# A change to a kernel

A Trainium2 kernel in raw Bass. Each change is traced through the code before it is run; then its result is given, and at the end why.

## The inputs

From the reference program:

~~~python
D_MODEL = 1024
BATCH = 1
SEQ = 256
DEPTH = 2
DEC_BATCH = 8
DEC_SEQ = 8
PAST_LEN = 2048
PAGE_SIZE = 128
POOL_GROUPS = 4
POOL_GROUP_DIM = 128
POOL_WIDTH = POOL_GROUPS * POOL_GROUP_DIM
POOL_WINDOWS = (2, 4, 8, 16)
POOL_BUF = max(POOL_WINDOWS) - 1
POOL_OUT_GROUP = D_MODEL // POOL_GROUPS
CONV_WIDTH = 512
CONV_KERNEL = 31
CONV_BUF = CONV_KERNEL - 1
DN_HEADS = 4
DN_DK = 128
DN_DV = 128
DN_QK = DN_HEADS * DN_DK
DN_V = DN_HEADS * DN_DV
QKV_WIDTH = 2 * DN_QK + DN_V
SHORT_KERNEL = 4
SHORT_BUF = SHORT_KERNEL - 1
CHUNK = 64
N_BRANCH = 3
POOL_OFF = 0
CONV_A_OFF = POOL_OFF + POOL_WIDTH
CONV_B_OFF = CONV_A_OFF + CONV_WIDTH
QKV_OFF = CONV_B_OFF + CONV_WIDTH
Z_OFF = QKV_OFF + QKV_WIDTH
DNA_OFF = Z_OFF + DN_V
DNB_OFF = DNA_OFF + DN_HEADS
GATE_OFF = DNB_OFF + DN_HEADS
IN_COLS = GATE_OFF + N_BRANCH * D_MODEL
D_FF = 2816
N_EXPERTS = 8
TOP_K = 2
D_FF_EXPERT = 1408
N_DENSE = (DEPTH + 1) // 2
N_MOE = DEPTH // 2
DEEPNORM_ALPHA = (2 * DEPTH) ** 0.25
~~~

The reference program's inputs, by name, type and shape:

~~~text
x_prompt: float32 [1, 256, 1024]
x_sample: float32 [8, 8, 1024]
state_pool: float32 [2, 8, 15, 512]
state_conv: float32 [2, 8, 30, 512]
state_qkv_conv: float32 [2, 8, 3, 1536]
state_delta: float32 [2, 8, 4, 128, 128]
w_in: float32 [2, 1024, 6664]
w_pool: float32 [2, 4, 128, 256]
pool_scale: float32 [2, 1024]
w_dw: float32 [2, 31, 512]
b_dw: float32 [2, 512]
conv_ln_g: float32 [2, 512]
conv_ln_b: float32 [2, 512]
w_conv_out: float32 [2, 512, 1024]
w_short: float32 [2, 4, 1536]
a_log: float32 [2, 4]
dt_bias: float32 [2, 4]
dn_norm_g: float32 [2, 128]
w_dn_out: float32 [2, 512, 1024]
w_out: float32 [2, 1024, 1024]
ln1_g: float32 [2, 1024]
ln1_b: float32 [2, 1024]
ffn_wg: float32 [1, 1024, 2816]
ffn_wu: float32 [1, 1024, 2816]
ffn_wd: float32 [1, 2816, 1024]
w_router: float32 [1, 1024, 8]
b_router: float32 [1, 8]
moe_wg: float32 [1, 8, 1024, 1408]
moe_wu: float32 [1, 8, 1024, 1408]
moe_wd: float32 [1, 8, 1408, 1024]
ln2_g: float32 [2, 1024]
ln2_b: float32 [2, 1024]
~~~

## The kernel

This version passes the check below. Parts that the changes do not touch are left out, as marked.

~~~python
import numpy as np
DEPTH, D, SEQ, NSEQ, TS = 2, 1024, 256, 8, 8
T = SEQ + NSEQ * TS
KT = D // 128
H = 4
CK, SK_, PB = 31, 4, 15
CB, SB = CK - 1, SK_ - 1
FT = 11
NE = 8
CAP = 128
ALPHA = (2 * DEPTH) ** 0.25
CHUNK = 64
# ... lines 13 to 17 left out
N_QKV, N_AB, N_POOL, N_Z, N_G, N_YP, N_YC, N_YD, N_WO = 12, 8, 4, 4, 24, 1, 4, 4, 8
# ... lines 19 to 23 left out
U_YC = U_YP + N_YP
U_YD = U_YC + N_YC
U_WO = U_YD + N_YD
# ... lines 27 to 43 left out
NPAR = _at
# ... lines 45 to 53 left out
def build(nc, io):
# ... lines 55 to 60 left out
    with ctx:
# ... lines 62 to 87 left out
        (cxp, cxs, pxp, pxs, E1) = lay(EXT, ("cxp", [128, H, CB + SEQ], f32), ("cxs", [128, H, NSEQ, CB + TS], f32),
                                       ("pxp", [128, H, PB + SEQ], f32), ("pxs", [128, H, NSEQ, PB + TS], f32))
        (Ss, E2) = lay(EXT, ("Ss", [128, H, NSEQ, 128], f32))
        (qxp, qxs, qh, qT, kT, vT, Z, S, oT, tp, ts, TEMP) = lay(
            max(E1, E2), ("qxp", [128, 2, SB + SEQ], f32), ("qxs", [128, 2, NSEQ, SB + TS], f32),
            ("qh", [128, 12, NSEQ, SB], f32),
            ("qT", [128, H, T], f32), ("kT", [128, H, T], f32), ("vT", [128, H, T], f32), ("Z", [128, H, T], f32),
            ("S", [128, H, 128], f32), ("oT", [128, H, T], f32),
            ("tp", [128, 12, SB], f32), ("ts", [128, 12, NSEQ, SB], f32))
        (NT, YY, vb, kb, eg, aT, decT, dif, cacc, XX, T1, NN, kd, yb, E3) = lay(
            TEMP, *[(n, [128, H, 128], f32) for n in ("NT", "YY", "vb", "kb", "eg", "aT", "decT")],
            ("dif", [128, H, T], f32),
            ("cacc", [128, H, T], f32), *[(n, [128, H, 128], f32) for n in ("XX", "T1", "NN", "kd")],
            ("yb", [128, 2, T], f32))
        gb, dec, uu, wT, vn, tt = XX, YY, XX, T1, NN, yb
        (vblk, _) = lay(E3 - size([1, 2, T]) - 4 * size([1, H, 128]), ("vblk", [64, NSEQ, 128], f32))
# ... lines 104 to 107 left out
        (Hh, Hl, acc, gbc, sg, hf, E6) = lay(HT, ("Hh", [128, FT, T], f32r), ("Hl", [128, FT, T], f32r),
                                             ("acc", [128, KT, T], f32), ("gbc", [128, NE, T], f32),
                                             ("sg", [128, 2, T], f32), ("hf", [128, 2, T], f32))
# ... lines 111 to 123 left out
        def sem(name):
            return ctx.enter_context(nc.semaphore(name))
        def C(name, rows=128):
            o, w = CON[name]
            return con[0:rows, o:o + w]
        def ones(rows=128, n=128):
            return C("ones", rows).broadcast_to([rows, n])
        def picked(i):
            o, _ = CON["pick"]
            return con[:, o + 7 - i:o + 15 - i]
        def spread(i):
            return C("ident", 8)[:, i:i + 1].broadcast_to([8, 128])
        def P(l, name, i=0):
            o, _ = PAR[name]
            return par[:, l, o + i:o + i + 1]
        def over(ap, n):
# ... lines 140 to 146 stand in the diff
        hist_zero, vch, ach = sem("hist_zero"), sem("vch"), sem("ach")
        qc_done, qt_done, qs_done, sqr_done = sem("qc_done"), sem("qt_done"), sem("qs_done"), sem("sqr_done")
        ssq_done, nrm_root, nrm_inv = sem("ssq_done"), sem("nrm_root"), sem("nrm_inv")
        tails_done = sem("tails_done")
# ... lines 151 to 157 stand in the diff
        yp_done, mix_done = sem("yp_done"), sem("mix_done")
        dmm, d_act, d_dve = sem("dmm"), sem("d_act"), sem("d_dve")
        gb_made, dif_made, kdec_made, eg_made = sem("gb_made"), sem("dif_made"), sem("kdec_made"), sem("eg_made")
        arg_made, dec_made, xy0_made = sem("arg_made"), sem("dec_made"), sem("xy0_made")
        s_zero, rms_sq, rms_sum, rms_inv, o_made = sem("s_zero"), sem("rms_sq"), sem("rms_sum"), sem("rms_inv"), sem("o_made")
        vblk_made = sem("vblk_made")
        fraw_in = [sem(f"fraw_in{i}") for i in range(5)]
        f_hi, f_lo, f_done = sem("f_hi"), sem("f_lo"), sem("f_done")
        f_silu, f_uev, f_dev, f_h = sem("f_silu"), sem("f_uev"), sem("f_dev"), sem("f_h")
        f_hhi, f_hlo, acc_init = sem("f_hhi"), sem("f_hlo"), sem("acc_init")
# ... lines 168 to 218 left out
        def number(l, t, name):
            return l * len(PROD) + [(a, b) for a, b, _ in PROD].index((t, name))
# ... lines 221 to 223 left out
        def read(l, t, name):
            return consumed(number(l, t, name))
        def dbank(j):
            return PS[4 + j % 4]
        SPL, NSPL = {"d": 0, "c": 4, "o": 8, "m": 12, "x1": 20, "x2": 28}, 36
        def split(l, name, i):
            return 8 + l * NSPL + SPL[name] + i + 1
        def x_split(l):
            return 8 if l == 0 else split(l - 1, "x2", 7)
# ... lines 233 to 238 stand in the diff
            return (conv_dve, l * PTAP + i + 1) if i < PTAP else (tap_added, tap_at(l, i, CK - 1))
        def tap_at(l, i, k):
            return (l * (4 - PTAP) + i - PTAP) * CK + k + 1
# ... lines 242 to 274 left out
        STEPS = []
        def whole(u):
            return [("part", (u, p)) for p in range(4)] + [("unit", u)]
        for u in range(N_QKV):
            STEPS += whole(u) + [("qconv", u)]
            STEPS += [("qact", u - 1)] if u else []
            STEPS += [("ssq", u - 2)] if 2 <= u < 10 else []
            STEPS += [("ab", 0)] if u == 3 else []
            STEPS += [("root", 0)] if u == 10 else []
# ... lines 284 to 292 stand in the diff
        STEPS += [("qact", 11)] + fill[:8]
        fill = fill[8:]
# ... lines 295 to 302 left out
        def ready(s):
            if s[0] == "pool":
                return ("unit", U_POOL + s[1][0]) in STEPS
            return s[1][1] > 0 or ("glu", s[1][0]) in STEPS
        CHAIN = [(t, n) for t, n, _ in PROD if n != "rs" and not (t == 2 and n[0] in "bs")]
        total, done = sum(weight(n) for _, n in CHAIN), 0.0
        early = sum(weight(n) for t, n in CHAIN if t < 2)
# ... lines 310 to 317 stand in the diff
                    STEPS += [todo.pop(0)]
        assert not fill and not taps and not ptaps
        STEPS += [("delta", (2, "rs"))] + whole(U_YD - 2)
        for i in range(H):
# ... lines 322 to 337 stand in the diff
                    m, c = divmod(n - 3, NB)
                    sp.wait_ge(w_lo, m * NU + min(2 * c + 2, NU))
                w = min(2, NU - 2 * b)
                sp.dma_start(raw[:, n % 3, 0:w, :], io["w_mix"][l, :, 2 * b:2 * b + w, :]).then_inc(raw_in[n % 3], 16)
            def load_experts(l):
                lo, hi = e_range(l)
                with sp.Fori(lo, hi) as e:
                    for i in range(FU):
                        sp.wait_ge(f_lo, e * FU + (i + 1))
                        k = KT if i < 2 * FT else FT
                        if l == 0:
                            o = i * UNIT if i < 2 * FT else 2 * FT * UNIT + (i - 2 * FT) * FUNIT
                            src = io["w_ffn"][bass.ds(e, 1), :, o:o + k * 128].rearrange("e p n -> p (e n)")
                            dst = fraw[:, i % 5, 0:k * 128]
                        else:
                            w = io["w_moe"][bass.ds(e - lo, 1)].rearrange("e p n -> p (e n)")
                            if i < 2 * FT:
                                o, n, c = (i % 2) * MG * FUNIT, FUNIT, i // 2
                            else:
                                o, n, c = (MG + MU) * FUNIT, D, i - 2 * FT
# ... lines 358 to 370 stand in the diff
                    if b == (U_G + 20) // 2:
                        sp.wait_ge(glu_done, 4 * (l + 1))
                        sp.wait_ge(*evicted(l, U_Z))
                        sp.wait_ge(tails_done, 12 * (l + 1))
                        for dst, src in ((io["o_conv_p"][l], cxp[:, :, SEQ:]), (io["o_conv_s"][l], cxs[:, :, :, :]),
                                         (io["o_pool_p"][l], pxp[:, :, SEQ:]), (io["o_pool_s"][l], pxs[:, :, :, :]),
                                         (io["o_qkv_p"][l], tp[:, :, :]), (io["o_qkv_s"][l], ts[:, :, :, :])):
                            sp.dma_start(dst, src).then_inc(out_done, 16)
                    if b == (U_YP + 2) // 2:
                        sp.wait_ge(d_made, 8 * (l + 1))
                        sp.wait_ge(*conved(l, PTAP - 1))
# ... lines 382 to 390 left out
                sp.wait_ge(split_lo, split(l, "m", 7))
                if l == 0:
                    load_experts(l)
                else:
                    with sp.Fori(0, NE) as e:
                        for i in range(MN):
                            sp.wait_ge(*m_rest_before(e, i))
                            o = min(i, MG + MU) * FUNIT + max(i - MG - MU, 0) * D
                            sp.dma_start(mraw[:, i % MRAW, 0:mwidth(i)],
                                         io["w_moe"][bass.ds(e, 1), :, o:o + mwidth(i)].rearrange("e p n -> p (e n)"))\
                                .then_inc(m_raw[i % MRAW], 16)
# ... lines 402 to 408 stand in the diff
        def _(pool):
            def expert_rests(l):
                with pool.Fori(*e_range(l)) as e:
                    for i in range(FU):
                        w = UNIT if i < 2 * FT else FUNIT
                        pool.wait_ge(f_hi, e * FU + (i + 1))
                        pool.tensor_tensor(fl[:, i % 3, 0:w], fraw[:, i % 5, 0:w],
                                           fh[:, i % 3, 0:w].bitcast(f32), ALU.subtract).then_inc(f_lo, 1)
            def rest(n):
                if n >= DEPTH * NU:
                    return
                l, u = divmod(n, NU)
                b = l * NB + u // 2
                pool.wait_ge(w_hi, n + 1)
                pool.tensor_tensor(Wl[:, n % 3, :], raw[:, b % 3, u % 2, :],
                                   Wh[:, n % 3, :].bitcast(f32), ALU.subtract).then_inc(w_lo, 1)
# ... lines 425 to 460 left out
        def _(act):
            steps = [0]
            def link(ins):
                steps[0] += 1
                ins.then_inc(ach, 1)
                act.wait_ge(ach, steps[0])
            def head(n):
                if n >= DEPTH * NU:
                    return
                l, u = divmod(n, NU)
                b = l * NB + u // 2
                act.wait_ge(raw_in[b % 3], (b // 3 + 1) * 16)
                if n >= 3:
                    act.wait_ge(unit_done, n - 2)
                act.activation(Wh[:, n % 3, :], raw[:, b % 3, u % 2, :], ACT.Copy).then_inc(w_hi, 1)
            def unit(l, u):
# ... lines 477 to 480 left out
                pr, sa = bank[:, 0:SEQ], bank[:, SEQ:T].rearrange("p (b t) -> p b t", b=NSEQ)
                if u < U_AB:
                    if u >= 2:
# ... lines 484 to 490 stand in the diff
                    act.activation(qxp[:, u % 2, SB:], pr, ACT.Copy)
                    act.activation(qxs[:, u % 2, :, SB:], sa, ACT.Copy).then_inc(evict_act, 1)
                elif u < U_POOL:
                    i = (u - U_AB) // 2
                    if (u - U_AB) % 2 == 0:
                        act.activation(cxp[:, i, CB:], pr, ACT.Copy, scale=0.5)
                        act.activation(cxs[:, i, :, CB:], sa, ACT.Copy, scale=0.5).then_inc(evict_act, 1)
                    else:
                        if i:
                            act.wait_ge(glu_done, l * 4 + i)
                        act.activation(std[:, :], bank[:, 0:T], ACT.Tanh, scale=0.5).then_inc(evict_act, 1)
# ... lines 502 to 526 left out
            def tap(l, i, k):
# ... lines 528 to 533 left out
                dst = cacc[:, i, :] if k == 0 else G[:, 20 + n % 4, :]
# ... lines 535 to 537 left out
                ins = act.activation(dst[:, SEQ:T].rearrange("p (b t) -> p b t", b=NSEQ), cxs[:, i, :, k:k + TS], f,
                                     scale=w, **kw)
# ... lines 540 to 545 left out
            def qact(l, i):
                dst = (qT, kT, vT)[i // 4][:, i % 4, :]
# ... lines 548 to 559 left out
            def ab_part(l):
# ... lines 561 to 567 left out
                act.activation(tmp3[:, 1, :, :], tmp3[:, 1, :, :], ACT.Ln, bias=1.0).then_inc(ab_act, 1)
                act.activation(tmp3[:, 2, 0, :], par[:, l, PAR["a_log"][0]:PAR["a_log"][0] + 4], ACT.Exp).then_inc(ab_act, 1)
                act.activation(sc[:, 1, :, :], ab[:, :, 4:8], ACT.Tanh, scale=0.5).then_inc(ab_act, 1)
            def ln(l, w):
                k, n0 = 8, ln_at(l, w)
                src = (None, X, acc)[w]
                for m in range(k):
                    act.wait_ge(ln_cent, n0 + m + 1)
                    if m >= 2:
                        act.wait_ge(ln_sqs, sqs_at(l, w) + m - 1)
                    act.activation(sq[:, m % 2, :], src[:, m, :], ACT.Square).then_inc(ln_sq, 1)
# ... lines 579 to 603 stand in the diff
                    act.wait_ge(d_made, l * 8 + 2 * i + 2)
                    act.activation(Xh[:, 4 + i, :], dif[:, i, :], ACT.Copy).then_inc(split_hi, 1)
            def csplit(l):
                for m in range(4):
                    act.wait_ge(csilu, l * 4 + m + 1)
                    act.activation(Xh[:, m, :], cacc[:, m, :], ACT.Copy, scale=0.5).then_inc(split_hi, 1)
            def delta(l, t, name):
# ... lines 611 to 664 left out
            def mix(l, m):
# ... lines 666 to 705 left out
            def experts():
                for q in range(0, 12, 2):
                    t, half, lo = q // 4, q // 2 % 2, q % 2
# ... lines 709 to 715 left out
                def gathered(e, n):
                    act.wait_ge(m_g, e * 4 + (n + 1))
                    dst = (xeh if n == 0 else xel)[:, 0:4, :]
# ... lines 719 to 725 left out
                with act.Fori(0, NE) as e:
# ... lines 727 to 730 left out
                    for i in range(MN):
# ... lines 732 to 738 left out
                        if i == 7 + SCAT:
                            act.wait_ge(m_pt, e + 1)
                            act.activation(gslot[:, :], PS[6][:, T:T + 1], ACT.Copy)
                            act.activation(PT[:, :], PS[6][:, 0:T], ACT.Copy).then_inc(m_ptc, 1)
                        if i == MG + MU - 1:
                            gathered(e + 1, 0)
                            gathered(e + 1, 2)
                            for c in range(3):
                                k = min(4, FT - 4 * c)
                                act.wait_ge(m_t, e * 3 + (c + 1))
                                act.activation(hTh[:, 4 * c:4 * c + k, :],
# ... lines 750 to 760 stand in the diff
                        part(l, *x)
                    elif kind == "unit":
# ... lines 763 to 767 left out
                    elif kind == "ab":
                        ab_part(l)
# ... lines 770 to 776 stand in the diff
                        csplit(l)
                    elif kind == "ln":
                        ln(l, x)
                    elif kind == "delta":
                        delta(l, *x)
                    elif kind == "rms":
# ... lines 783 to 790 stand in the diff
                    router(l)
# ... lines 792 to 798 stand in the diff
                head((l + 1) * NU)
                head((l + 1) * NU + 1)
        @block.tensor
        def _(pe):
# ... lines 803 to 806 left out
            def part(l, u, p):
                n = l * NU + u
# ... lines 809 to 824 stand in the diff
                    if p == 0:
                        pe.wait_ge(split_lo, split(l, "d", 3))
                    for m in (2 * p, 2 * p + 1):
                        bank_free(pe, l, g + m)
                        c = slice(128 * m, 128 * m + 128)
                        mm3(gbank(l, g + m)[:, 0:T], hi[:, c], lo[:, c], Xh[:, 4 + m // 2, :], Xl[:, 4 + m // 2, :],
# ... lines 831 to 835 left out
                else:
                    k0 = 0 if u < U_YD else 4
                    m = p // 2
                    if p == 0 and u in (U_YC, U_YD):
                        pe.wait_ge(split_lo, split(l, "c" if u < U_YD else "o", 3))
                    if p % 2 == 0:
                        bank_free(pe, l, g + m)
                    for k in (2 * (p % 2), 2 * (p % 2) + 1):
                        c = slice(512 * m + 128 * k, 512 * m + 128 * k + 128)
                        ins = mm3(gbank(l, g + m)[:, 0:T], hi[:, c], lo[:, c], Xh[:, k0 + k, :], Xl[:, k0 + k, :],
                                  k == 0, k == 3)
# ... lines 847 to 852 stand in the diff
                for t in range(3):
                    for k in range(KT):
                        ins = pe.matmul(PS[6][0:rows(t), 8 * t:8 * t + 8], X[:, k, cols(t)], wab[:, k, :],
                                        start=(k == 0), stop=(k == KT - 1))
                ins.then_inc(ab_done, 1)
            def ln(l, w):
                k, n0 = 8, ln_at(l, w)
                src = (None, X, acc)[w]
                if w == 1:
                    pe.wait_ge(*read(l, 2, "s31"))
# ... lines 863 to 873 left out
            def delta(l, t, name):
# ... lines 875 to 916 left out
                elif name in ("kt", "vt"):
# ... lines 918 to 920 left out
                    src = kT if name == "kt" else vT
# ... lines 922 to 996 left out
                else:
                    h, half = int(name[1]), int(name[2])
# ... lines 999 to 1018 left out
            def experts():
                for q in range(12):
                    t, half, lo = q // 4, q // 2 % 2, q % 2
# ... lines 1022 to 1036 left out
                def gather(e, n):
                    src, half = (xth if n < 2 else xtl), n % 2
# ... lines 1039 to 1107 left out
            def ffn(l):
                lo, hi = e_range(l)
                with pe.Fori(lo, hi) as e:
                    for i in range(FU):
# ... lines 1112 to 1119 left out
                            pe.wait_ge(f_dev, e * 8 + (8 + p - 2 * FT + 1))
                        pe.wait_ge(f_lo, e * FU + (5 + i + 1))
                        if i == 2 * FT:
# ... lines 1123 to 1128 stand in the diff
                        ins.then_inc(f_done, 1)
            pe.sem_inc(m_done, MN)
            pe.sem_inc(m_ylo, 1)
            pe.sem_inc(m_acc, 2)
            pe.sem_inc(f_done, 3)
# ... lines 1134 to 1140 stand in the diff
                        part(l, *x)
# ... lines 1142 to 1158 stand in the diff
                        ffn(l)
                ln(l, 2)
        @block.vector
        def _(dve):
# ... lines 1163 to 1167 left out
            def link(ins):
                dve.wait_ge(vch, step(ins))
            def seqs(ap):
                return ap.rearrange("p (b t) -> p b t", b=NSEQ)
            def qconv(l, i):
                dst = (qT, kT, vT)[i // 4][:, i % 4, :]
# ... lines 1174 to 1176 left out
                for k in range(SK_):
                    w = P(l, "w_short", SK_ * i + k)
                    for part in (0, 1):
                        src = qxp[:, s, k:k + SEQ] if part == 0 else qxs[:, s, :, k:k + TS]
# ... lines 1181 to 1191 left out
            def qact(l, i):
                dst = (qT, kT, vT)[i // 4][:, i % 4, :]
# ... lines 1194 to 1222 left out
            def pool(l, i, part):
# ... lines 1224 to 1226 left out
                if True:
                    src = pxp[:, i, :] if part == 0 else pxs[:, i, :, :]
# ... lines 1229 to 1249 left out
            def tap(l, i, k):
                w = P(l, "w_dw", CK * i + k)
                for part in (0, 1):
                    src = cxp[:, i, k:k + SEQ] if part == 0 else cxs[:, i, :, k:k + TS]
# ... lines 1254 to 1265 left out
            def ln(l, w):
                k, n0 = 8, ln_at(l, w)
                src = (None, X, acc)[w]
                dve.wait_ge(ln_sum, 2 * l + w)
                for m in range(k):
                    if w == 1:
                        dve.wait_ge(*evicted(l, FIRST[U_WO + m]))
                    else:
                        dve.wait_ge(acc_ready, l + 1)
                    dve.scalar_tensor_tensor(out=src[:, m, :], in0=PS[6][:, 0:T], scalar=-1.0 / (128 * k), in1=src[:, m, :],
                                             op0=ALU.mult, op1=ALU.add).then_inc(ln_cent, 1)
# ... lines 1277 to 1300 stand in the diff
                    dve.tensor_tensor(Xl[:, 4 + i, :], dif[:, i, :], Xh[:, 4 + i, :].bitcast(f32), ALU.subtract)\
                        .then_inc(split_lo, 1)
            def csplit(l):
                for m in range(4):
                    dve.wait_ge(split_hi, split(l, "c", m))
                    dve.scalar_tensor_tensor(out=Xl[:, m, :], in0=cacc[:, m, :], scalar=0.5,
                                             in1=Xh[:, m, :].bitcast(f32), op0=ALU.mult, op1=ALU.subtract)\
                        .then_inc(split_lo, 1)
            def delta(l, t, name):
# ... lines 1310 to 1322 left out
                if name[0] == "n":
                    i = int(name[1])
                    dst = (qT if i < 4 else kT)[:, i % 4, :]
# ... lines 1326 to 1369 left out
                elif name == "A":
                    link(dve.tensor_tensor(decT[0:r, :, 0:r], decT[0:r, :, 0:r], over(C("cum_" + p, r), H), ALU.mult))
                    dve.wait_ge(*read(l, 0, "n3"))
                    dst = eg[:, :, :] if t < 2 else wT[:, :, 64:128]
# ... lines 1374 to 1404 left out
                elif name == "p":
                    dve.wait_ge(*read(l, t, "u"))
# ... lines 1407 to 1409 left out
                    dve.tensor_tensor(at[0], at[0], both[:, :, :, 0, :], ALU.subtract).then_inc(inc, 1)
                elif name == "o":
                    dve.wait_ge(*read(l, t, "p"))
                    dve.tensor_tensor(oT[:, :, cols(t)], oT[:, :, cols(t)], b4, ALU.add).then_inc(inc, 1)
                elif name == "v":
                    dve.wait_ge(*read(l, t, "v"))
# ... lines 1416 to 1429 stand in the diff
                                         op0=ALU.mult, op1=ALU.mult).then_inc(o_made, 1)
                dve.wait_ge(split_hi, split(l, "o", h))
                dve.tensor_tensor(Xl[:, 4 + h, :], oT[:, h, :], Xh[:, 4 + h, :].bitcast(f32), ALU.subtract)\
                    .then_inc(split_lo, 1)
            def part(l, u, p):
                if u != U_YP:
                    return
                for m in (2 * p, 2 * p + 1):
                    dve.wait_ge(*evicted(l, FIRST[U_YP] + m))
                    dve.scalar_tensor_tensor(out=G[:, m, :], in0=G[:, m, :], scalar=1.0, in1=yb[:, m % 2, :],
                                             op0=ALU.add, op1=ALU.mult).then_inc(yp_done, 1)
# ... lines 1441 to 1455 left out
            def mix(l, m):
# ... lines 1457 to 1470 left out
            def ffn(l):
                lo, hi = e_range(l)
                def rest(e, j):
                    dve.wait_ge(f_hhi, e * FT + (j + 1))
                    dve.tensor_tensor(Hl[:, j, :], hf[:, j % 2, :], Hh[:, j, :].bitcast(f32), ALU.subtract).then_inc(f_hlo, 1)
# ... lines 1476 to 1526 left out
            def experts():
                for q in range(1, 12, 2):
                    t, half = q // 4, q // 2 % 2
# ... lines 1530 to 1557 left out
                def gathered(e, n):
                    dve.wait_ge(m_g, e * 4 + (n + 1))
                    dst = (xeh if n == 1 else xel)[:, 4:8, :]
# ... lines 1561 to 1571 left out
                def add(e, m):
# ... lines 1573 to 1585 left out
                with dve.Fori(0, NE) as e:
# ... lines 1587 to 1590 left out
                    for i in range(MN):
# ... lines 1592 to 1600 left out
                        if i == MG + MU - 1:
# ... lines 1602 to 1609 left out
                            for c in range(3):
                                k = min(4, FT - 4 * c)
                                dve.wait_ge(m_thi, e * 3 + (c + 1))
                                dve.tensor_tensor(hTl[:, 4 * c:4 * c + k, :],
                                                  PS[3 + c][:, 0:128 * k].rearrange("p (k n) -> p k n", k=k),
                                                  hTh[:, 4 * c:4 * c + k, :].bitcast(f32), ALU.subtract).then_inc(m_tlo, 1)
                y_full(NE)
                y_rest(NE)
# ... lines 1618 to 1627 stand in the diff
                        part(l, *x)
                    elif kind == "unit":
# ... lines 1630 to 1639 left out
                        root(l)
                    elif kind == "pool":
                        pool(l, *x)
# ... lines 1643 to 1649 stand in the diff
                        csplit(l)
                    elif kind == "ln":
                        ln(l, x)
                    elif kind == "delta":
                        if x == (0, "gc"):
                            if l:
# ... lines 1656 to 1671 stand in the diff
                ln(l, 2)
def _constants():
    i, j = np.arange(128)[:, None], np.arange(128)[None, :]
# ... lines 1675 to 1694 left out
    put("before", np.tile((np.arange(NE)[None, :] < np.arange(NE)[:, None]).astype(np.float32).ravel(), (128, 1)))
# ... lines 1696 to 1698 left out
def kernel(**inputs):
# ... lines 1700 to 1708 left out
    mix, wab = [], []
    for l in L:
        w = a["w_in"][l]
        pool, ca, cb, qkv, z = w[:, 0:512], w[:, 512:1024], w[:, 1024:1536], w[:, 1536:3072], w[:, 3072:3584]
# ... lines 1713 to 1729 left out
    par = np.zeros((128, DEPTH, NPAR), np.float32)
    for l in L:
        for name, v in (("w_dw", _tiles(a["w_dw"][l]).transpose(0, 2, 1)), ("b_dw", _tiles(a["b_dw"][l])),
                        ("cg", _tiles(a["conv_ln_g"][l])), ("cb", _tiles(a["conv_ln_b"][l])),
                        ("w_short", _tiles(a["w_short"][l]).transpose(0, 2, 1)), ("pscale", _tiles(a["pool_scale"][l])),
                        ("dn_g", _tiles(a["dn_norm_g"][l])), ("ln1_g", _tiles(a["ln1_g"][l])), ("ln1_b", _tiles(a["ln1_b"][l])),
                        ("ln2_g", _tiles(a["ln2_g"][l])), ("ln2_b", _tiles(a["ln2_b"][l])),
# ... lines 1737 to 1743 left out
    arrays = {
        "x": x.reshape(T, KT, 128).transpose(2, 1, 0), "con": _constants(), "par": par,
        "w_router": a["w_router"][0].reshape(KT, 128, NE).transpose(1, 0, 2), "b_router": np.tile(a["b_router"][0], (128, 1)),
# ... lines 1747 to 1758 left out
    io = {k: nc.dram_tensor(k, v.shape, mybir.dt.from_np(v.dtype), kind="ExternalInput").ap() for k, v in arrays.items()}
    io |= {k: nc.dram_tensor(k, s, mybir.dt.float32, kind="ExternalOutput").ap() for k, s in outs.items()}
# ... lines 1761 to 1772 left out
~~~

## The check

Each version is built for the chip and then run in the instruction-level simulator with its race detector on. The run must end, and the outputs must be finite and agree with the reference within bounds. A version can fail by a data race, a semaphore race, a deadlock, NaN or inf, wrong values, a read of memory that it has not written, or a refusal by the build. The simulator fills memory that was never written with NaN and refuses most reads of bytes that still belong to an earlier tile. The race detector takes semaphore waits and drains, with what follows from them, as order. Queue order serves between TensorE's matmuls and transposes, except in the row-tile case below; on another engine it does not order a compute instruction's write after an earlier compute instruction's read, whatever the distance. It also counts as data races, when nothing orders them, two engines on one PSUM bank and 32-partition quadrant, reads included; two matmuls from different row tiles of one tiling mode into one bank and quadrant; and two Pool instructions in which different Q7 cores both read or both write the same 16 partitions, the cores being counted from each operand's start partition. A wait on an engine's compute instruction covers its earlier compute instructions. Most reads of SBUF or PSUM bytes last written under another tensor's name are refused, padding included.

## Change 1, to the kernel above

~~~diff
--- before.py
+++ after.py
@@ -140,7 +140,8 @@
             return ap.unsqueeze(1).broadcast_to([ap.shape[0], n, ap.shape[1]])
         def along(ap, n):
             return ap.unsqueeze(2).broadcast_to([ap.shape[0], ap.shape[1], n])
-        in_ready, state_in, ss_in, out_done = sem("in_ready"), sem("state_in"), sem("ss_in"), sem("out_done")
+        xa_in, xb_in, par_in, con_in, qh_in = sem("xa_in"), sem("xb_in"), sem("par_in"), sem("con_in"), sem("qh_in")
+        state_in, ss_in, out_done = sem("state_in"), sem("ss_in"), sem("out_done")
         raw_in = [sem(f"raw_in{i}") for i in range(3)]
         w_hi, w_lo, unit_done = sem("w_hi"), sem("w_lo"), sem("unit_done")
         evict_act, evict_dve = sem("evict_act"), sem("evict_dve")
@@ -151,7 +152,7 @@
         ab_done, ab_copied, ab_act, ab_dve = sem("ab_done"), sem("ab_copied"), sem("ab_act"), sem("ab_dve")
         glu_done, conv_dve, tap_made, tap_added, z_done, d_made = sem("glu_done"), sem("conv_dve"), sem("tap_made"), sem("tap_added"), sem("z_done"), sem("d_made")
         ln_sum, ln_cent, ln_sq, ln_sqs = sem("ln_sum"), sem("ln_cent"), sem("ln_sq"), sem("ln_sqs")
-        ln_std, ln_norm, aff_done = sem("ln_std"), sem("ln_norm"), sem("aff_done")
+        ln_std, ln_norm, aff_done, caff_done = sem("ln_std"), sem("ln_norm"), sem("aff_done"), sem("caff_done")
         yp_seen = sem("yp_seen")
         csig, csilu = sem("csig"), sem("csilu")
         split_hi, split_lo = sem("split_hi"), sem("split_lo")
@@ -233,6 +234,10 @@
         LNT = [4, 8, 8]
         def ln_at(l, w):
             return l * sum(LNT) + sum(LNT[:w])
+        def shifts(l, w):
+            return 16 * l + 8 * (w - 1)
+        def router_next(l, w):
+            return (l, w) == (DEPTH - 1, 1)
         def sqs_at(l, w):
             return ln_at(l, w) - l - (w > 0)
         def conved(l, i):
@@ -284,9 +289,9 @@
         fill = []
         for u in range(U_AB, U_YD - 2):
             if u == U_YP:
-                fill += [("dsplit", 0)]
+                fill += [("dsplit", 0), ("gap", 0), ("gap", 0)]
             if u == U_YC:
-                fill += [("csplit", 0)]
+                fill += [("csplit", 0), ("gap", 0)]
             fill += whole(u)
             if U_AB <= u < U_POOL and (u - U_AB) % 2:
                 fill += [("glu", (u - U_AB) // 2)]
@@ -310,8 +315,8 @@
         queues = [(fill, len(fill), 0.0, total), (taps, len(taps), 5.0, early), (ptaps, len(ptaps), 8.0, early)]
         for t, n in CHAIN:
             STEPS += [("delta", (t, n))]
-            if n == "cv":
-                STEPS += [("cnorm", 0)]
+            if t == 2 and n in ("cv", "t1", "y1", "t2"):
+                STEPS += [("cnorm", ("cv", "t1", "y1", "t2").index(n))]
             done += weight(n)
             for todo, count, lo, hi in queues:
                 while todo and count - len(todo) < count * (done - lo) / (hi - lo) and (todo is fill or ready(todo[0])):
@@ -322,16 +327,13 @@
             STEPS += [("delta", (2, f"b{i}")), ("rms", i)]
         STEPS += whole(U_YD - 1)
         for i in range(4):
-            STEPS += whole(U_YD + i)
-        STEPS += [("mix", i) for i in range(8)]
+            STEPS += whole(U_YD + i) + ([("mix", 2 * i - 2), ("mix", 2 * i - 1)] if i else [])
+        STEPS += [("mix", 6), ("mix", 7)]
         for i in range(8):
-            STEPS += whole(U_WO + i) + [("delta", (2, f"s{i // 2}{i % 2}"))]
+            STEPS += ([("vblk", i // 2)] if i % 2 == 0 else []) + whole(U_WO + i) + [("delta", (2, f"s{i // 2}{i % 2}"))]
         STEPS += [("ln", 1)]
         @block.sync
         def _(sp):
-            for dst, src in ((X[:, :, :], io["x"]), (con[:, :], io["con"]), (wrt[:, :, :], io["w_router"]),
-                             (par[:, :, :], io["par"]), (brt[:, :], io["b_router"])):
-                sp.dma_start(dst, src).then_inc(in_ready, 16)
             def load_block(l, b):
                 n = l * NB + b
                 if n >= 3:
@@ -358,13 +360,21 @@
                             src = w[:, o:o + k * n].rearrange("p (k n) -> p k n", n=n)[:, :, 128 * c:128 * c + 128]
                             dst = fraw[:, i % 5, 0:k * 128].rearrange("p (k n) -> p k n", n=128)
                         sp.dma_start(dst, src).then_inc(fraw_in[i % 5], 16)
+            sp.dma_start(X[:, 0:4, :], io["x"][:, 0:4, :]).then_inc(xa_in, 16)
             for l in range(DEPTH):
-                for b in range(2):
-                    load_block(l, b)
-                if l:
+                load_block(l, 0)
+                if l == 0:
+                    sp.dma_start(X[:, 4:8, :], io["x"][:, 4:8, :]).then_inc(xb_in, 16)
+                    sp.dma_start(par[:, :, :], io["par"]).then_inc(par_in, 16)
+                else:
                     sp.wait_ge(split_lo, x_split(l))
-                for dst, src in ((wab[:, :, :], io["w_ab"][l]), (qh[:, :, :, :], io["st_qkv"][l]),
-                                 (cxs[:, :, :, :], io["st_conv"][l]), (pxs[:, :, :, :], io["st_pool"][l])):
+                sp.dma_start(qh[:, :, :, :], io["st_qkv"][l]).then_inc(qh_in, 16)
+                load_block(l, 1)
+                if l == 0:
+                    for dst, src in ((con[:, :], io["con"]), (wrt[:, :, :], io["w_router"]), (brt[:, :], io["b_router"])):
+                        sp.dma_start(dst, src).then_inc(con_in, 16)
+                for dst, src in ((wab[:, :, :], io["w_ab"][l]), (cxs[:, :, :, :], io["st_conv"][l]),
+                                 (pxs[:, :, :, :], io["st_pool"][l])):
                     sp.dma_start(dst, src).then_inc(state_in, 16)
                 for b in range(2, NB):
                     load_block(l, b)
@@ -402,7 +412,7 @@
                     with sp.If(overflow(sp)):
                         sp.wait_ge(m_acc, 2 + 8 * (NE + 1))
                         load_experts(l)
-            sp.wait_ge(aff_done, DEPTH * sum(LNT))
+            sp.wait_ge(aff_done, shifts(DEPTH, 1))
             sp.dma_start(io["y"], X[:, :, :]).then_inc(out_done, 16)
             sp.wait_ge(out_done, (NOUT * DEPTH + 1) * 16)
         @block.gpsimd
@@ -484,7 +494,11 @@
                         act.wait_ge(qc_done, l * 12 + u - 1)
                     if u == 0:
                         act.wait_ge(hist_zero, 4 * (l + 1))
-                        act.wait_ge(state_in, 64 * (l + 1))
+                        act.wait_ge(qh_in, 16 * (l + 1))
+                    if u == 5:
+                        act.wait_ge(state_in, 48 * (l + 1))
+                        act.wait_ge(par_in, 16)
+                        act.wait_ge(con_in, 48)
                     act.activation(qxs[:, u % 2, :, 0:SB], qh[:, u, :, :], ACT.Copy)
                     act.activation(tp[:, u, :], bank[:, SEQ - SB:SEQ], ACT.Copy)
                     act.activation(ts[:, u, :, :], sa[:, :, TS - SB:TS], ACT.Copy).then_inc(tails_done, 1)
@@ -579,25 +593,31 @@
                 act.wait_ge(ln_sqs, sqs_at(l, w) + k)
                 act.activation(std[:, :], PS[7][:, 0:T], ACT.Sqrt, scale=1.0 / (128 * k),
                                bias=(4e-5 if w == 1 else 1e-5)).then_inc(ln_std, 1)
-                gname, bname = (None, ("ln1_g", "ln1_b"), ("ln2_g", "ln2_b"))[w]
+                if (l, w) == (DEPTH - 1, 2):
+                    return
                 for m in range(k):
-                    act.wait_ge(ln_norm, n0 + m + 1)
-                    act.activation(X[:, m, :], X[:, m, :], ACT.Identity, scale=P(l, gname, m), bias=P(l, bname, m))\
-                        .then_inc(aff_done, 1)
-                if (l, w) != (DEPTH - 1, 2):
-                    act.wait_ge(aff_done, n0 + k)
-                    for m in range(k):
+                    if router_next(l, w):
+                        act.wait_ge(aff_done, shifts(l, w) + m + 1)
                         act.activation(Xh[:, m, :], X[:, m, :], ACT.Copy).then_inc(split_hi, 1)
-            def cnorm(l):
-                for m in range(4):
-                    act.wait_ge(ln_norm, ln_at(l, 0) + m + 1)
-                    act.activation(cacc[:, m, :], cacc[:, m, :], ACT.Identity, scale=P(l, "cg", m), bias=P(l, "cb", m))\
-                        .then_inc(aff_done, 1)
-                for m in range(4):
-                    act.wait_ge(aff_done, ln_at(l, 0) + m + 1)
-                    if m >= 2:
+                    else:
+                        act.wait_ge(ln_norm, n0 + m + 1)
+                        act.activation(Xh[:, m, :], X[:, m, :], ACT.Identity, bias=P(l, ("ln1_b", "ln2_b")[w - 1], m))\
+                            .then_inc(split_hi, 1)
+            def cnorm(l, stage):
+                if stage == 1:
+                    for m in range(4):
+                        act.wait_ge(ln_norm, ln_at(l, 0) + m + 1)
+                        act.activation(cacc[:, m, :], cacc[:, m, :], ACT.Identity, scale=P(l, "cg", m), bias=P(l, "cb", m))\
+                            .then_inc(caff_done, 1)
+                if stage == 2:
+                    for m in range(4):
+                        act.wait_ge(caff_done, l * 4 + m + 1)
+                        if m < 2:
+                            act.activation(sq[:, m, :], cacc[:, m, :], ACT.Tanh, scale=0.5).then_inc(csig, 1)
+                if stage == 3:
+                    for m in (2, 3):
                         act.wait_ge(csilu, l * 4 + m - 1)
-                    act.activation(sq[:, m % 2, :], cacc[:, m, :], ACT.Tanh, scale=0.5).then_inc(csig, 1)
+                        act.activation(sq[:, m % 2, :], cacc[:, m, :], ACT.Tanh, scale=0.5).then_inc(csig, 1)
             def dsplit(l):
                 act.wait_ge(unit_done, l * NU + U_YP)
                 for i in range(4):
@@ -750,11 +770,12 @@
                                                PS[3 + c][:, 0:128 * k].rearrange("p (k n) -> p k n", k=k), ACT.Copy)\
                                     .then_inc(m_thi, 1)
                 y_head(NE)
-            act.wait_ge(in_ready, 80)
             for m in range(KT):
+                if m % 4 == 0:
+                    act.wait_ge(xa_in if m < 4 else xb_in, 16)
                 act.activation(Xh[:, m, :], X[:, m, :], ACT.Copy).then_inc(split_hi, 1)
-            head(0)
-            head(1)
+                if m % 4 == 3:
+                    head(m // 4)
             for l in range(DEPTH):
                 for kind, x in STEPS:
                     if kind == "part":
@@ -770,7 +791,7 @@
                     elif kind == "ptap":
                         tap(l, *x)
                     elif kind == "cnorm":
-                        cnorm(l)
+                        cnorm(l, x)
                     elif kind == "dsplit":
                         dsplit(l)
                     elif kind == "csplit":
@@ -783,8 +804,6 @@
                         rms(l, x)
                     elif kind == "mix":
                         mix(l, x)
-                act.wait_ge(aff_done, ln_at(l, 2))
-                act.activation(acc[:, :, :], X[:, :, :], ACT.Copy, scale=ALPHA).then_inc(acc_init, 1)
                 if l == 0:
                     ffn(l)
                 else:
@@ -792,7 +811,6 @@
                     experts()
                     with act.If(overflow(act)):
                         act.wait_ge(m_acc, 2 + 8 * (NE + 1))
-                        act.activation(acc[:, :, :], X[:, :, :], ACT.Copy, scale=ALPHA).then_inc(acc_init, 1)
                         gates_everywhere()
                         ffn(l)
                 ln(l, 2)
@@ -809,16 +827,16 @@
                 g = FIRST[u]
                 hi, lo = Wh[:, n % 3, :], Wl[:, n % 3, :]
                 if p == 0:
-                    if u == 0:
-                        pe.wait_ge(split_lo, x_split(l))
                     pe.wait_ge(w_lo, n + 1)
                 if u < U_YP or u >= U_WO:
                     xh, xl = (Xh, Xl) if u < U_YP else (Mh, Ml)
                     if p == 0:
-                        if u == U_WO:
-                            pe.wait_ge(split_lo, split(l, "m", 7))
                         bank_free(pe, l, g)
                     for k in (2 * p, 2 * p + 1):
+                        if u == 0:
+                            pe.wait_ge(split_lo, x_split(l) - KT + k + 1)
+                        if u == U_WO:
+                            pe.wait_ge(split_lo, split(l, "m", k))
                         c = slice(128 * k, 128 * k + 128)
                         ins = mm3(gbank(l, g)[:, 0:T], hi[:, c], lo[:, c], xh[:, k, :], xl[:, k, :], k == 0, k == KT - 1)
                 elif u == U_YP:
@@ -847,6 +865,8 @@
                 if p == 3:
                     ins.then_inc(unit_done, 1)
             def ssq(l, i):
+                if (l, i) == (0, 0):
+                    pe.wait_ge(con_in, 48)
                 pe.wait_ge(sqr_done, l * 8 + i + 1)
                 pe.matmul(PS[4][0:8, 0:T], picked(i), sq[:, i % 2, :], start=(i == 0), stop=(i == 7)).then_inc(ssq_done, 1)
             def ab_part(l):
@@ -1123,6 +1143,8 @@
                             pe.wait_ge(f_hlo, e * FT + (2 + FT))
                         n, xh, xl = (KT, Xh, Xl) if i < 2 * FT else (FT, Hh, Hl)
                         for k in range(n):
+                            if i == 0:
+                                pe.wait_ge(split_lo, split(l, "x1", k))
                             c = slice(128 * k, 128 * k + 128)
                             ins = mm3(PS[i % 6][:, 0:T], fh[:, i % 3, c], fl[:, i % 3, c], xh[:, k, :], xl[:, k, :],
                                       k == 0, k == n - 1)
@@ -1134,7 +1156,6 @@
             pe.sem_inc(f_uev, 2)
             pe.sem_inc(f_hlo, 2)
             pe.sem_inc(f_dev, 8)
-            pe.wait_ge(in_ready, 80)
             for l in range(DEPTH):
                 for kind, x in STEPS:
                     if kind == "part":
@@ -1142,17 +1163,20 @@
                     elif kind == "ssq":
                         ssq(l, x)
                     elif kind == "ab":
-                        pe.wait_ge(state_in, 64 * (l + 1))
+                        pe.wait_ge(state_in, 48 * (l + 1))
+                        if l:
+                            pe.wait_ge(aff_done, shifts(l, 1))
                         ab_part(l)
                     elif kind == "ln":
                         ln(l, x)
                     elif kind == "delta":
                         delta(l, *x)
-                pe.wait_ge(split_lo, split(l, "x1", 7))
                 if l == 0:
                     ffn(l)
                 else:
+                    pe.wait_ge(aff_done, shifts(l, 2))
                     router(l)
+                    pe.wait_ge(split_lo, split(l, "x1", 7))
                     experts()
                     with pe.If(overflow(pe)):
                         gates_everywhere()
@@ -1277,24 +1301,51 @@
                 dve.wait_ge(ln_std, 2 * l + w)
                 dve.wait_ge(ln_cent, n0 + k)
                 link(dve.reciprocal(rstd[:, :], std[:, :]))
-                for m in range(k):
-                    dve.tensor_tensor(X[:, m, :], src[:, m, :], rstd[:, :], ALU.mult).then_inc(ln_norm, 1)
-                if (l, w) != (DEPTH - 1, 2):
+                gain, bias = ("ln1_g", "ln1_b") if w == 1 else ("ln2_g", "ln2_b")
+                def scaled(m):
+                    dve.scalar_tensor_tensor(out=X[:, m, :], in0=src[:, m, :], scalar=P(l, gain, m), in1=rstd[:, :],
+                                             op0=ALU.mult, op1=ALU.mult).then_inc(ln_norm, 1)
+                def shifted(m):
+                    dve.wait_ge(ln_norm, n0 + m + 1)
+                    dve.tensor_scalar(X[:, m, :], X[:, m, :], P(l, bias, m), None, ALU.add).then_inc(aff_done, 1)
+                def rest(m):
+                    dve.wait_ge(split_hi, split(l, "x1" if w == 1 else "x2", m))
+                    dve.scalar_tensor_tensor(out=Xl[:, m, :], in0=X[:, m, :], scalar=P(l, bias, m),
+                                             in1=Xh[:, m, :].bitcast(f32), op0=ALU.add, op1=ALU.subtract).then_inc(split_lo, 1)
+                if (l, w) == (DEPTH - 1, 2) or router_next(l, w):
                     for m in range(k):
-                        dve.wait_ge(split_hi, split(l, "x1" if w == 1 else "x2", m))
-                        dve.tensor_tensor(Xl[:, m, :], X[:, m, :], Xh[:, m, :].bitcast(f32), ALU.subtract)\
-                            .then_inc(split_lo, 1)
-            def cnorm(l):
+                        scaled(m)
+                    for m in range(k):
+                        shifted(m)
+                    if w == 1:
+                        for m in range(k):
+                            dve.wait_ge(split_hi, split(l, "x1", m))
+                            dve.tensor_tensor(Xl[:, m, :], X[:, m, :], Xh[:, m, :].bitcast(f32), ALU.subtract)\
+                                .then_inc(split_lo, 1)
+                else:
+                    scaled(0)
+                    for m in range(1, k):
+                        scaled(m)
+                        rest(m - 1)
+                    rest(k - 1)
+                    for m in range(k):
+                        shifted(m)
+            def acc_start(l):
+                dve.wait_ge(aff_done, shifts(l, 2))
+                dve.tensor_scalar(acc[:, :, :], X[:, :, :], ALPHA, None, ALU.mult).then_inc(acc_init, 1)
+            def cnorm(l, stage):
                 n0 = ln_at(l, 0)
-                dve.wait_ge(*read(l, 2, "cv"))
-                dve.wait_ge(ln_cent, n0 + 4)
-                link(dve.reciprocal(rstd[:, :], std[:, :]))
-                for m in range(4):
-                    dve.tensor_tensor(cacc[:, m, :], cacc[:, m, :], rstd[:, :], ALU.mult).then_inc(ln_norm, 1)
-                for m in range(4):
-                    dve.wait_ge(csig, l * 4 + m + 1)
-                    dve.scalar_tensor_tensor(out=cacc[:, m, :], in0=sq[:, m % 2, :], scalar=1.0, in1=cacc[:, m, :],
-                                             op0=ALU.add, op1=ALU.mult).then_inc(csilu, 1)
+                if stage == 0:
+                    dve.wait_ge(*read(l, 2, "cv"))
+                    dve.wait_ge(ln_cent, n0 + 4)
+                    link(dve.reciprocal(rstd[:, :], std[:, :]))
+                    for m in range(4):
+                        dve.tensor_tensor(cacc[:, m, :], cacc[:, m, :], rstd[:, :], ALU.mult).then_inc(ln_norm, 1)
+                if stage == 3:
+                    for m in range(4):
+                        dve.wait_ge(csig, l * 4 + m + 1)
+                        dve.scalar_tensor_tensor(out=cacc[:, m, :], in0=sq[:, m % 2, :], scalar=1.0, in1=cacc[:, m, :],
+                                                 op0=ALU.add, op1=ALU.mult).then_inc(csilu, 1)
             def dsplit(l):
                 for i in range(4):
                     dve.wait_ge(split_hi, split(l, "d", i))
@@ -1416,14 +1467,14 @@
                 elif name[0] == "s":
                     h, half = int(name[1]), int(name[2])
                     q = slice(4 * half, 4 * half + 4)
-                    if half == 0:
-                        dve.wait_ge(dmm, j)
-                        dve.tensor_tensor(vblk[:, :, :], over(vn[0:64, h, :], NSEQ), along(C("ind_s", 64), 128), ALU.mult)\
-                            .then_inc(vblk_made, 1)
-                        link(dve.tensor_tensor(Ss[:, h, :, :], Ss[:, h, :, :], along(gs[:, h, :], 128), ALU.mult))
                     dve.wait_ge(dmm, j + 1)
                     dve.tensor_tensor(Ss[:, h, q, :], Ss[:, h, q, :], b[:, :].rearrange("p (n d) -> p n d", n=4), ALU.add)\
                         .then_inc(inc, 1)
+            def vblk_of(l, h):
+                dve.wait_ge(dmm, number(l, 2, f"s{h}0"))
+                dve.tensor_tensor(vblk[:, :, :], over(vn[0:64, h, :], NSEQ), along(C("ind_s", 64), 128), ALU.mult)\
+                    .then_inc(vblk_made, 1)
+                link(dve.tensor_tensor(Ss[:, h, :, :], Ss[:, h, :, :], along(gs[:, h, :], 128), ALU.mult))
             def rms(l, h):
                 dve.wait_ge(*read(l, 2, f"b{h}"))
                 dve.scalar_tensor_tensor(out=oT[:, h, :], in0=oT[:, h, :], scalar=0.5, in1=Z[:, h, :],
@@ -1618,10 +1669,10 @@
                 for m in range(8):
                     add(NE, m)
                 dve.wait_ge(m_acc, 2 + 8 * (NE + 1))
-            dve.wait_ge(in_ready, 80)
             for m in range(KT):
                 dve.wait_ge(split_hi, m + 1)
                 dve.tensor_tensor(Xl[:, m, :], X[:, m, :], Xh[:, m, :].bitcast(f32), ALU.subtract).then_inc(split_lo, 1)
+            dve.wait_ge(par_in, 16)
             for l in range(DEPTH):
                 for kind, x in STEPS:
                     if kind == "part":
@@ -1643,7 +1694,7 @@
                     elif kind == "tap":
                         tap(l, *x)
                     elif kind == "cnorm":
-                        cnorm(l)
+                        cnorm(l, x)
                     elif kind == "dsplit":
                         dsplit(l)
                     elif kind == "csplit":
@@ -1656,16 +1707,21 @@
                                 dve.wait_ge(out_done, l * NOUT * 16)
                             dve.memset(S[:, :, :], 0.0).then_inc(s_zero, 1)
                         delta(l, *x)
+                    elif kind == "vblk":
+                        vblk_of(l, x)
                     elif kind == "rms":
                         rms(l, x)
                     elif kind == "mix":
                         mix(l, x)
                 if l == 0:
+                    acc_start(l)
                     ffn(l)
                 else:
                     router(l)
+                    acc_start(l)
                     experts()
                     with dve.If(overflow(dve)):
+                        acc_start(l)
                         gates_everywhere()
                         ffn(l)
                 dve.sem_inc(acc_ready, 1)
~~~

### Trace

**1. Hunks in order.**
- Semaphores: `in_ready` goes; `xa_in`, `xb_in`, `par_in`, `con_in`, `qh_in`, `caff_done` come.
- `shifts`, `router_next` added. STEPS gains `gap`, staged `cnorm`, interleaved `mix`, `vblk`.
- sync: split input DMAs, `qh` ahead of block 1, `state_in` now 48 per layer, final wait on `aff_done`.
- act: waits at u 0 and 5; `ln` writes `Xh` with bias applied; `cnorm` in stages; `acc` start removed.
- PE: per-k `split_lo` waits; `con_in`; `aff_done` before ab and router.
- dve: `scaled`/`rest`/`shifted` in `ln`; `acc_start`; `vblk_of`; `par_in`.

**2. Input semaphores.** `qh_in` takes one DMA per layer, 16(l+1). `con_in` takes three, 48. `state_in` takes three per layer, 48(l+1): 48, then 96. Layer 1's DMAs are issued after `sp.wait_ge(split_lo, x_split(l))`. No count is off.

**3. Does act read `par` before its wait at u == 5?** The `ab` step follows u == 3 and reads `a_log`. At u == 2 act runs `act.wait_ge(qc_done, l * 12 + u - 1)`, value 1. Vector's `qconv` increments that after `dve.wait_ge(par_in, 16)`. The read is therefore ordered behind the DMA.

**4. Does anything read `X` too early?** Act waits `xa_in` at m=0 and `xb_in` at m=4. Vector reads `X[m]` after `split_hi` m+1. PE's ab reads `X` directly, but unit 0 has waited `split_lo` 1..8, which carries both DMAs. `head(0)` needs block 0, issued straight after the first half of X, so nothing stalls.

**5. PE split counts.** `x_split(l) - KT + k + 1`: l=0 gives 1, 5, 8 for k=0, 4, 7. For l=1, `x_split` is `split(0,"x2",7)` = 8+28+8 = 44, giving 37, 41, 44, which are `split(0,"x2",k)`. The "m" wait at l=0 is 21..28 and "x1" is 29..36. Each names exactly the tile read.

**6. `aff_done`.** `shifts(0,2)`=8, `shifts(1,1)`=16, `shifts(1,2)`=24, `shifts(2,1)`=32. Vector increments it 8 times in each of four norms, 32 in total. Act in the `router_next` norm waits 17..24. PE waits 16 before ab in layer 1 and 24 before the router. All match.

**7. `cnorm` stages.** Stage 0 makes `ln_norm`; act stage 1 makes `caff_done` 1..4; stage 2 fills `sq[:,0]` and `sq[:,1]`; stage 3 on act waits `csilu` 1 and 2 before reusing them, while vector stage 3 waits `csig` 1..4. There is no circle inside the stages. Could `csplit` come ahead of stage 3? It stands 12 entries from the end of `fill` (itself, a gap, two units of 5). The weights and the tail of PROD are left out, so the place of `t2` against it cannot be computed.

**8. `vblk_of`.** It waits `dmm` at `number(l,2,"s{h}0")`, the same j as before, so every product before s{h}0 is done. PE's earlier read of `vblk`, s(h-1)1, is below j. Moving it ahead of a WO unit adds no dependence on that unit.

**9. `mix` interleave.** Unit U_YD+i makes groups 2i and 2i+1 (`m = p // 2`), and mix 2i-2, 2i-1 follow it, using those of unit i-1. PE's per-k wait matches. The mix body and `Mh`'s placement are left out.

**10. Vector `ln`, ordinary branch, at (l,w) = (0,1).** The issue order is scaled0, scaled1, rest0, scaled2, rest1, ..., scaled7, rest6, rest7, shifted0, ..., shifted7. `rest(m)` reads `X[:, m, :]`: `in0=X[:, m, :]`, with `.then_inc(split_lo, 1)`. `shifted(m)` writes the same bytes: `dve.tensor_scalar(X[:, m, :], X[:, m, :], ...)`, behind `dve.wait_ge(ln_norm, n0 + m + 1)`. Question: is the write ordered after the read on this same engine?

Queue order alone does not count for a write after a read on Vector under the check. For the write to be ordered after the read, a wait or an explicit drain must cover rest(m). With n0 = 4, shifted0 waits `ln_norm` 5, the completion of scaled0, issued before rest0.

**11. Indirect cover.** rest7 waits `split_hi` at `split(0,"x1",7)`. Act raises it after `act.wait_ge(ln_norm, n0 + m + 1)` = 12, which is scaled7. A wait on scaled7 covers earlier Vector instructions: rest0 to rest5. Hence m = 0..5 are ordered.

For m = 6, rest6 is issued after scaled7. The waits from there to shifted6 are rest7's `split_hi` (reaches only scaled7) and `ln_norm` 5..11, all scaled instructions. For m = 7, rest7 is followed by `ln_norm` up to 12, again scaled7. Vector never waits on `split_lo` here, and act's part of this norm does not wait on it either. The reads by rest6 and rest7 have nothing ordering them before the writes by shifted6 and shifted7.

**12. Does DRAIN order it?** The Trainium skill's VectorE page describes the per-op DRAIN as a start-to-start gap and warns that it is no data-visibility fence. It concerns read-after-write; either way it is no explicit drain or semaphore wait in the program, so the detector gains no edge. The act read of `X[6]` into `Xh` is ordered, since rest6 waited its `split_hi`. Only the Vector pair stays open. It recurs at (0,2).

**13. `router_next` and last branches.** shifted(m) follows scaled(m) with its `ln_norm` wait; in (1,1) the later reads of `X` wait `split_hi`, which act raises after `aff_done`. These are ordered.

**14. `acc_start`.** It waits `aff_done` 8 or 24, then reads X and writes `acc` from SBUF; the operands are legal for Vector. `rest` uses fp32 SBUF inputs and a [128,1] scalar, also legal. Act's `Xh` is the rounded X+bias and rest subtracts it from the same sum, so the values agree.

**15. Weighing.** The unseen position of `csplit` is only a possible deadlock. The pair rest6/shifted6 (and rest7/shifted7) in layer 0's first norm is present on every schedule: a read then a write of `X[:, 6, :]` on Vector with no covering wait. The values would likely come out right on the chip, but the race detector is expected to report it. The forecast is a data race.

Verdict before the run: it fails with a data race (chance of passing: 14 in 100).

### Result

The version passed the check.

## Why change 1 passed

A near version failed with a semaphore race:

~~~text
SemaphoreRace: Activation (I-2043) waits for semaphore $100 x_in >= 16, which can be met by SP (I-137) (incremented it to 16) and also by SP (I-139) (incremented it to 32): on hardware the wait may pass after either.
~~~

From that version to this one:

~~~diff
--- before.py
+++ after.py
@@ -141,5 +141,5 @@
         def along(ap, n):
             return ap.unsqueeze(2).broadcast_to([ap.shape[0], ap.shape[1], n])
-        x_in, par_in, con_in, qh_in = sem("x_in"), sem("par_in"), sem("con_in"), sem("qh_in")
+        xa_in, xb_in, par_in, con_in, qh_in = sem("xa_in"), sem("xb_in"), sem("par_in"), sem("con_in"), sem("qh_in")
         state_in, ss_in, out_done = sem("state_in"), sem("ss_in"), sem("out_done")
         raw_in = [sem(f"raw_in{i}") for i in range(3)]
@@ -361,9 +361,9 @@
                             dst = fraw[:, i % 5, 0:k * 128].rearrange("p (k n) -> p k n", n=128)
                         sp.dma_start(dst, src).then_inc(fraw_in[i % 5], 16)
-            sp.dma_start(X[:, 0:4, :], io["x"][:, 0:4, :]).then_inc(x_in, 16)
+            sp.dma_start(X[:, 0:4, :], io["x"][:, 0:4, :]).then_inc(xa_in, 16)
             for l in range(DEPTH):
                 load_block(l, 0)
                 if l == 0:
-                    sp.dma_start(X[:, 4:8, :], io["x"][:, 4:8, :]).then_inc(x_in, 16)
+                    sp.dma_start(X[:, 4:8, :], io["x"][:, 4:8, :]).then_inc(xb_in, 16)
                     sp.dma_start(par[:, :, :], io["par"]).then_inc(par_in, 16)
                 else:
@@ -773,5 +773,5 @@
             for m in range(KT):
                 if m % 4 == 0:
-                    act.wait_ge(x_in, 16 if m < 4 else 32)
+                    act.wait_ge(xa_in if m < 4 else xb_in, 16)
                 act.activation(Xh[:, m, :], X[:, m, :], ACT.Copy).then_inc(split_hi, 1)
                 if m % 4 == 3:
~~~

The easiest place to break was the split load of `X`. Its halves are two DMAs from SP, both in flight. In the near version both incremented `x_in`, and Activation waited for 16 before reading `X[:, 0:4, :]`. The message says that wait can be met by I-137 or by I-139. They are the first-half and second-half loads, the only two DMAs that increment `x_in`. The Trainium skill's DMA page gives the chip side: a DMA's increment arrives as up to 16 separate completions, so two DMAs sharing a semaphore can fill a count before either has landed.

Here each half has its own semaphore, and `act.wait_ge(xa_in if m < 4 else xb_in, 16)` names the load it needs. `con_in` is shared by three DMAs, but both its waits ask for all 48. `qh_in` and `state_in` are reused in layer 1 only after `sp.wait_ge(split_lo, x_split(l))`, value 44, so layer 0's waits are long past.

For `rest(6)` and `rest(7)` before `shifted(6)` and `shifted(7)` on Vector, the printed lines show no covering wait. The run reported nothing there. Why the detector accepts that pair is not shown.

The trace in hindsight. Step 15 went wrong, on the strength of steps 11 and 12. It says the pair is "present on every schedule" and "the race detector is expected to report it"; the run reported none. The trace's count of the waits stands: `shifted(6)` waits for `ln_norm` 11, which is `scaled(6)`, issued before `rest(6)`. What was assumed is that a missing wait between those two would surely be reported. The printed code gives no line that refutes this, so only the result does.

Step 4 visited the deciding place but asked only whether anything reads `X` too early. It did not ask whether two increments could meet one wait. The diff gives the answer: `.then_inc(xa_in, 16)` and `.then_inc(xb_in, 16)` are on separate semaphores. Step 2 added up totals for `con_in` without noting that only the full 48 is ever awaited.

The deadlock over `csplit` left open in steps 7 and 15 is not in this version, since the run ended. The counts in steps 5 and 6 recount correctly.

To carry over. When one load is split into DMAs in flight together, check that each wait for part of the data has its own semaphore, or that a shared one is awaited only at its full total.
